# A change to a kernel

A Trainium2 kernel in raw Bass. Each change is traced through the code before it is run; then its result is given, and at the end why.

## The inputs

From the reference program:

~~~python
D_MODEL = 1024
BATCH = 1
SEQ = 512
DEPTH = 1
DEC_BATCH = 1
DEC_SEQ = 32
PAST_LEN = 1024
CHUNK = 64
N_META = 16
CONV_CH = 512
CONV_WIDTH = 31
SB_HEADS = 8
SB_HEAD_DIM = 64
SB_WIDTH = SB_HEADS * SB_HEAD_DIM
MIX_WIDTH = CONV_CH + SB_WIDTH
IN_WIDTH = 2 * CONV_CH + 3 * SB_WIDTH
Q_BLOCK = 128
N_GROUPS = 4
EXPERTS_PER_GROUP = 8
N_EXPERTS = N_GROUPS * EXPERTS_PER_GROUP
TOP_K = 2
D_EXPERT = 256
EPS = 1e-6
kernel_name = 'hymba_conformer_stickbreak_hmoe_stream'
_drawn_inputs = setup_inputs
def setup_inputs(seed: int = 0) -> dict:
    key = jax.random.key(seed)
    ks = jax.random.split(key, 24)
    f32 = jnp.float32
    nrm = lambda k, shape, s: jax.random.normal(k, shape, f32) * s
    return {
        'x_prompt': nrm(ks[0], (BATCH, SEQ, D_MODEL), 1.0),
        'x_sample': nrm(ks[1], (DEC_BATCH, DEC_SEQ, D_MODEL), 1.0),
        'cache_k': nrm(ks[2], (DEPTH, DEC_BATCH, PAST_LEN, SB_HEADS, SB_HEAD_DIM), 1.0),
        'cache_v': nrm(ks[3], (DEPTH, DEC_BATCH, PAST_LEN, SB_HEADS, SB_HEAD_DIM), 1.0),
        'cache_conv': nrm(ks[4], (DEPTH, DEC_BATCH, CONV_WIDTH - 1, CONV_CH), 0.5),
        'meta_tokens': nrm(ks[5], (N_META, D_MODEL), 1.0),
        'g_mix': 1.0 + nrm(ks[6], (DEPTH, D_MODEL), 0.02),
        'w_in': nrm(ks[7], (DEPTH, D_MODEL, IN_WIDTH), D_MODEL ** -0.5),
        'conv_w': nrm(ks[8], (DEPTH, CONV_WIDTH, CONV_CH), CONV_WIDTH ** -0.5),
        'conv_b': nrm(ks[9], (DEPTH, CONV_CH), 0.02),
        'conv_ln_g': 1.0 + nrm(ks[10], (DEPTH, CONV_CH), 0.02),
        'conv_ln_b': nrm(ks[11], (DEPTH, CONV_CH), 0.02),
        'g_sb': 1.0 + nrm(ks[12], (DEPTH, SB_WIDTH), 0.02),
        'w_out': nrm(ks[13], (DEPTH, MIX_WIDTH, D_MODEL), MIX_WIDTH ** -0.5),
        'g_ffn': 1.0 + nrm(ks[14], (DEPTH, D_MODEL), 0.02),
        'w_router_group': nrm(ks[15], (DEPTH, D_MODEL, N_GROUPS), D_MODEL ** -0.5),
        'b_router_group': nrm(ks[16], (DEPTH, N_GROUPS), 0.01),
        'w_router_expert': nrm(ks[17], (DEPTH, D_MODEL, N_EXPERTS), D_MODEL ** -0.5),
        'b_router_expert': nrm(ks[18], (DEPTH, N_EXPERTS), 0.01),
        'w_expert_in': nrm(ks[19], (DEPTH, N_EXPERTS, D_MODEL, 2 * D_EXPERT), D_MODEL ** -0.5),
        'w_expert_out': nrm(ks[20], (DEPTH, N_EXPERTS, D_EXPERT, D_MODEL), D_EXPERT ** -0.5),
        'g_final': 1.0 + nrm(ks[21], (D_MODEL,), 0.02),
    }
def setup_inputs(seed=0):
    import zlib
    import numpy as np
    out = dict(_drawn_inputs(seed))
    spreads = {}
    factors = {'conv_ln_b': 3.663,
     'g_ffn': 2.726,
     'b_router_group': 8.0,
     'b_router_expert': 4.091,
     'g_final': 2.749}
    for name, (base, spread) in spreads.items():
        noise = np.random.default_rng([zlib.crc32(name.encode()), seed]).standard_normal(out[name].shape)
        drawn = base * np.exp(spread * noise) if base else spread * noise
        out[name] = __import__('jax').numpy.asarray(drawn.astype(out[name].dtype))
    for name, factor in factors.items():
        out[name] = (out[name] * factor).astype(out[name].dtype)
    return out
~~~

## The kernel

This version passes the check below. Parts that the changes do not touch are left out, as marked.

~~~python
from contextlib import ExitStack
import concourse.bass as bass
from concourse import mybir
ALU = mybir.AluOpType
ACT = mybir.ActivationFunctionType
AX = mybir.AxisListType
F32 = mybir.dt.float32
F32R = mybir.dt.float32r
BF16 = mybir.dt.bfloat16
I32 = mybir.dt.int32
U32 = mybir.dt.uint32
P = 128
# ... lines 13 to 15 left out
NI = CC // P
HEADS, HD = 8, 64
META, SEQ, TS, PAST = 16, 512, 32, 1024
TP = META + SEQ
S0 = TP + 16
COLS = S0 + TS
HALF = COLS // 2
DENSE = TP + TS
PROJ = DENSE // 2
ROWS = [P, P, P, P, COLS - 4 * P]
# ... lines 26 to 54 left out
def build(nc, x_prompt, x_sample, cache_k, cache_v, cache_conv, meta, g_mix, w_in, conv_w, conv_b,
          ln_g, ln_b, g_sb, w_out, g_ffn, w_rg, b_rg, w_re, b_re, w_ei, w_eo, g_fin,
          y_p, y_s, nk_p, nv_p, ncv_p, nk_s, nv_s, ncv_s):
    with ExitStack() as ctx:
# ... lines 59 to 62 left out
        ps = ctx.enter_context(nc.psum_tensor("ps", [P, 8, 512], F32))
        x = sb("x", [P, NC, D])
        def sb_rounded(name, cols):
            with nc.sbuf_tensor(name, [P, cols], F32R) as t:
# ... lines 67 to 96 left out
        mixt = ht
# ... lines 98 to 102 left out
        wout = cw[:, :].rearrange("p (k n) -> p k n", k=8)
        def part(lo, n):
            return big[:, lo:lo + n]
# ... lines 106 to 128 left out
        def two(lo):
            return part(lo, 1024).rearrange("p (a t) -> p a t", a=2)
# ... lines 131 to 144 left out
        wi5 = [(slice(0, 6), lowf[:, 9216:12288].rearrange("p (k n) -> p k n", k=6)),
               (slice(6, KD), lowf[:, 6144:7168].rearrange("p (k n) -> p k n", k=2))]
# ... lines 147 to 172 left out
        def late(lo, n):
            return cw[:, 2048 + lo:2048 + lo + n]
        def early(lo, n):
            return rest[:, 1672 + lo:1672 + lo + n]
# ... lines 177 to 213 left out
        sum_banks = [slice(0, 2), slice(2, 4), slice(6, 8), slice(4, 6), slice(0, 2)]
# ... lines 215 to 253 left out
        mean_done = sem("mean_done")
        spread_done = sem("spread_done")
        dev_ready = sem("dev_ready")
# ... lines 257 to 285 left out
        co_ready = sem("co_ready")
        small_stored = sem("small_stored")
        res_done = sem("res_done")
        x2_ready = sem("x2_ready")
# ... lines 290 to 335 left out
        ssq3_ready = sem("ssq3_ready")
        yo_ready = sem("yo_ready")
        yo_stored = sem("yo_stored")
        N_CONST = 14
        EARLY_CONST = 9
        def many(qb):
            return [dict(qb=qb, i=i, n=P * qb + P, lo=512 - P * qb - P) for i in range(NI)]
        def few(unit, q0, p0, keys):
            sts = [dict(few=unit, q0=q0, p0=p0, own=True, n=32, src=kt, k0=q0, more=True)]
            for k0 in range(keys - 512, -1, -512):
                sts.append(dict(few=unit, q0=q0, p0=p0, own=False, n=512, src=ckt if unit == 0 else kt, k0=k0, more=k0 > 0))
            return sts
        new, kept = few(1, 512, 0, 512), few(0, S0, 32, PAST)
        groups = [many(0), [new[0], kept[0], new[1], kept[1], kept[2]], many(1), many(2), many(3)]
        CHUNK_OF = (0, 4, 1, 2, 3)
        order = groups[0] + [dict(ko=0)] + groups[1] + [dict(ko=1)] + groups[2] + [dict(ko=2)] + groups[3] + groups[4]
        NQ = len(order)
        steps = [st for st in order if "n" in st]
        NS = len(steps)
        for s, st in enumerate(steps):
            st["s"] = s
        for q, st in enumerate(order):
            st["q"], st["bank"] = q, 2 * ((NQ - 1 - q) % 2)
        for g, sts in enumerate(groups):
            for n, st in enumerate(sts):
                st.update(g=g, first=n == 0, last=n == len(sts) - 1)
        group_end = [sts[-1]["q"] for sts in groups]
        O_BANK = (6, 7, 6, 7, 6)
        def step_at(q):
            return order[q] if 0 <= q < NQ and "n" in order[q] else None
        def group_at(q):
            return group_end.index(q) if q in group_end else None
# ... lines 368 to 374 stand in the diff
        sums_of = lambda n: sum(not direct(m) for m in range(n))
        product_of = lambda n: part(19008 + 592 * (n % 6) if n % 6 < 4 else 15516 + 590 * (n % 6 - 4), CW)
        SHARED_SUMS = sums_of(len(shared)) + 1
        DVE_PIECES = 6
        proj_bank = lambda j: 2 * (j % 3)
        LN_ROOT = NC + NC + 1
        block = ctx.enter_context(nc.Block())
        def by_partition(t, k):
            return t.rearrange("p (q k) -> p k q", k=k)
        def each_further_tile(eng, tile, before=lambda: None):
            eng.wait_ge(ent_ready, 1)
            most = eng.value_load(cnt[0:1, NE:NE + 1], min_val=0, max_val=COLS)
            with eng.If(most > TILE):
                before()
                n = eng.alloc_register("tiles")
                eng.reg_mov(n, 0)
                with eng.Fori(0, NE) as e:
                    tokens = eng.value_load(cnt[0:1, bass.ds(e, 1)], min_val=0, max_val=COLS)
                    with eng.If(tokens > TILE):
                        tiles = eng.snap((tokens + (TILE - 1)) // TILE, min_val=2, max_val=NTILE)
                        with eng.Fori(1, tiles) as t:
                            tile(eng.snap(n, min_val=0, max_val=2 * NTILE), e, t)
                            eng.reg_add(n, n, 1)
        @block.sync
        def _(sp):
            xp = x_prompt[0]
            sp.dma_start(x[0:META, 0, :], meta).then_inc(x_loaded[0], 16)
            sp.dma_start(x[META:P, 0, :], xp[0:P - META]).then_inc(x_loaded[0], 16)
            for r, g in enumerate((g_mix, conv_b, ln_g, ln_b, g_sb)):
                lo = 0 if r == 0 else 8 + 4 * (r - 1)
                k = 8 if r == 0 else 4
                sp.dma_start(vecrow[lo:lo + k, :], g[0].rearrange("(k n) -> k n", k=k)).then_inc(vec_loaded, 16)
            w3 = w_in[0].rearrange("(k p) n -> p k n", p=P)
            def load_x(c):
                lo = P * c - META
                sp.dma_start(x[:, c, :], xp[lo:lo + P]).then_inc(x_loaded[c], 16)
# ... lines 411 to 426 left out
            for j, lo in enumerate(starts):
                if j >= WSLOTS:
                    sp.wait_ge(proj_done, j - WSLOTS + 1)
                sp.dma_start(win[j % WSLOTS], w3[:, :, lo:lo + P]).then_inc(win_loaded[j % WSLOTS], 16)
# ... lines 431 to 457 left out
            sp.dma_start(wout, w_out[0].rearrange("(k p) n -> p k n", p=P)).then_inc(wout_loaded, 16)
# ... lines 459 to 465 left out
                sp.dma_start(bias36[:, 0:NG], b_rg[0:1].broadcast_to([P, NG])).then_inc(router_loaded, 16)
                sp.dma_start(bias36[:, NG:], b_re[0:1].broadcast_to([P, NE])).then_inc(router_loaded, 16)
            def store_small():
                sp.wait_ge(co_ready, 2)
                sp.dma_start(ncv_p[0, 0], co[0][0:HIST, :]).then_inc(small_stored, 16)
                sp.dma_start(ncv_s[0, 0], co[1][0:HIST, :]).then_inc(small_stored, 16)
            def load_wi(e):
                if e >= WI_SLOTS:
                    sp.wait_ge(gu_done, (e - WI_SLOTS) // 2 + 1)
                rows = w_ei[0, e].rearrange("(p k) n -> p k n", p=P)
                if e % WI_SLOTS == 5:
                    for ks, dst in wi5:
                        sp.dma_start(dst, rows[:, ks]).then_inc(wi_loaded[5], 16)
                else:
                    sp.dma_start(wi[e % WI_SLOTS], rows).then_inc(wi_loaded[e % WI_SLOTS], 16)
            def load_one_wo(e):
                if e >= WO_SLOTS:
                    sp.wait_ge(y_done, (e - WO_SLOTS) // 2 + 1)
                sp.dma_start(wo[e % WO_SLOTS], w_eo[0, e].rearrange("(p k) n -> p k n", p=P)).then_inc(wo_loaded[e % WO_SLOTS], 16)
            def load_wo(g):
                for e in (2 * g, 2 * g + 1):
                    load_one_wo(e)
            load_router()
            load_wi(2)
            sp.wait_ge(mixb_ready, NC)
            load_wi(3)
            load_wo(1)
            load_one_wo(5)
            sp.wait_ge(mixa_ready, NI)
            load_wi(0)
            load_one_wo(0)
            store_small()
# ... lines 498 to 510 stand in the diff
            sp.wait_ge(gsub_ready, 3)
            sp.wait_ge(gathered[0], 16)
            load_wi(5)
            load_one_wo(4)
            sp.wait_ge(ent_ready, 1)
            load_one_wo(6)
            for g in range(RING, PAIRS - HALVED - 1):
                load_wi(2 * g + 1)
                load_wi(2 * g + 2)
                if g > RING:
                    load_one_wo(2 * g)
                load_one_wo(2 * g + 1)
            load_wi(2 * (PAIRS - HALVED) - 1)
            load_wo(PAIRS - HALVED - 1)
            for g in range(PAIRS - HALVED, PAIRS):
                sp.wait_ge(gu_done, (2 * g + 1 - WI_SLOTS) // 2 + 1)
                def load_part(ks, e, landed):
                    sp.dma_start(wi[e % WI_SLOTS][:, ks],
                                 w_ei[0, e].rearrange("(p k) n -> p k n", p=P)[:, ks]).then_inc(landed, 16)
                middle = 6 if g == PAIRS - 1 else KD
                for e in (2 * g, 2 * g + 1):
                    load_part(slice(0, 4), e, wi_loaded[e % WI_SLOTS])
                for e in (2 * g, 2 * g + 1):
                    load_part(slice(4, middle), e, wi_rest_loaded[e])
                if middle < KD:
                    for half in range(2):
                        load_part(slice(middle, KD), 2 * g + half, wi_end_loaded[half])
                load_wo(g)
            sp.wait_ge(y_done, PAIRS - 2)
            sp.dma_start(gfn, g_fin.rearrange("(a d) -> a d", a=1).broadcast_to([P, D])).then_inc(gfn_loaded, 16)
            def more(n, e, t):
                sp.wait_ge(more_free, n + 1)
# ... lines 543 to 551 left out
            for c in range(NC):
                for k, dst in enumerate((y0[c], y1[c])):
                    lo = k * COLS + P * c
                    sp.dma_start(dst[0:ROWS[c], :], y_dram[lo:lo + ROWS[c], :]).then_inc(y_loaded[c], 16)
# ... lines 556 to 731 left out
        def _(pe):
# ... lines 733 to 744 left out
            def values(c, between):
                w, cols = ROWS[c], slice(P * c, P * c + ROWS[c])
                if c >= 2:
                    pe.wait_ge(v_ready, c - 1 if c < 4 else c)
                if c == 0:
                    pe.wait_ge(ht_ready, 1)
                    for k in range(KD):
# ... lines 752 to 755 left out
                        mm = pe.matmul(ps[:, 4, :], ht[:, k, cols], wv[:, k, :], start=k == 0, stop=k == KD - 1,
                                       skip_group_check=True)
                elif c < NC - 1:
                    pe.wait_ge(ht_hi_ready, ROUNDED_AT[c])
                    for m, (h, wts) in enumerate(((ht_hi, wv_hi), (ht_hi, wv_lo), (ht_lo, wv_hi))):
# ... lines 761 to 764 left out
                        for k in range(KD):
                            if c == 1 and m < 2 and k % 2 == 0:
                                pe.wait_ge((w_hi_ready, w_lo_ready)[m], k // 2 + 1)
                            mm = pe.matmul(ps[:, 4 + c % 2, :], h[:, k, cols], wts[:, k, :],
                                           start=m == 0 and k == 0, stop=m == 2 and k == KD - 1, skip_group_check=True)
                else:
                    pe.wait_ge(ht_ready, c + 1)
                    for k in range(KD):
                        for n in range(2):
                            mm = pe.matmul(ps[w * n:w * n + w, 4 + n, 0:CC // 2], ht[:, k, cols],
                                           wv[:, k, CC // 2 * n:CC // 2 * n + CC // 2], start=k == 0, stop=k == KD - 1,
                                           skip_group_check=True)
# ... lines 777 to 795 left out
            def product(j, half, k, w, h, first, last):
                cols = slice(PROJ * half, PROJ * half + PROJ)
                return pe.matmul(ps[:, proj_bank(j) + half, 0:PROJ], w[:, k, :], h[:, k, cols], start=first, stop=last,
                                 skip_group_check=True)
# ... lines 800 to 850 left out
            def scores(st):
                bank_free(st["q"])
                bank, n = st["bank"], st["n"]
                if "qb" in st:
# ... lines 855 to 858 left out
                    for a in range(2):
                        mm = pe.matmul(ps[:, bank + a, n - P:n], identb[:, :], later[:, :], start=False, stop=True,
                                       skip_group_check=True)
# ... lines 862 to 867 left out
                for i in range(NI):
                    for a in range(2):
                        mm = pe.matmul(ps[32 * i:32 * i + 32, bank + a, 0:n], qt[64 * a:64 * a + 64, i, q0:q0 + 32],
                                       st["src"][64 * a:64 * a + 64, i, k0:k0 + n], start=True, stop=True, skip_group_check=True)
                if st["own"]:
                    for i in range(NI):
                        r = slice(32 * i, 32 * i + 32)
                        for a in range(2):
                            mm = pe.matmul(ps[r, bank + a, 0:n], identb[r, r], later[r, r], start=False, stop=True,
                                           skip_group_check=True)
# ... lines 878 to 893 left out
            def weigh(st):
                s, g, n, w = st["s"], st["g"], st["n"], wtt[st["s"] % 2]
                pe.wait_ge(wtt_ready, s + 1)
                if st["first"]:
# ... lines 898 to 901 left out
                if "qb" in st:
                    for a in range(2):
                        h = 2 * st["i"] + a
                        for b in range(n // P):
                            mm = pe.matmul(ps[:, O_BANK[g], 64 * h:64 * h + 64], w[:, a, P * b:P * b + P],
                                           v[:, b, 64 * h:64 * h + 64], start=h == 0 and b == 0, stop=True, skip_group_check=True)
# ... lines 908 to 913 left out
                for b in range(max(1, n // P)):
                    r = slice(st["p0"], st["p0"] + n) if st["own"] else slice(0, P)
                    vals = v[r, 4, :] if st["own"] else (cv if st["src"] is ckt else v)[:, st["k0"] // P + b, :]
                    for a in range(2):
                        for i in range(NI):
                            h = 2 * i + a
                            o = P * st["few"] + 64 * a
                            mm = pe.matmul(ps[32 * i:32 * i + 32, O_BANK[g], o:o + 64], w[r, a, P * b + 32 * i:P * b + 32 * i + 32],
                                           vals[:, 64 * h:64 * h + 64], start=st["first"] and a == 0, stop=True, skip_group_check=True)
# ... lines 923 to 933 left out
                bank_free(st["q"])
                for c in ((0, 1), (2, 3), (4,))[st["ko"]]:
                    w = ROWS[c]
                    for i in range(NI):
                        mm = pe.transpose(ps[0:w, st["bank"] + c % 2, P * i:P * i + P], kt[:, i, P * c:P * c + w], ident[:, :])
                mm.then_inc(ko_turned, 1)
            def mean():
                pe.wait_ge(w_ready, NS - 1)
                pe.wait_ge(sums_ready, 1)
                for half in range(2):
                    mm = pe.matmul(ps[:, MEAN_BANK + half, 0:HALF], nones[:, :], ysum[:, HALF * half:HALF * half + HALF],
                                   start=True, stop=True)
                mm.then_inc(mean_done, 1)
            def variance():
                pe.wait_ge(w_ready, NS)
                pe.wait_ge(sums_ready, 2)
                for c in range(NC):
                    lo = min(P * c, COLS - P)
                    mm = pe.matmul(ps[:, LN_BANK, c:c + 1], sqsum[:, lo:lo + P], nones[:, 0:1],
                                   start=c == 0, stop=True, skip_group_check=True)
                mm.then_inc(var_done, 1)
            def spread():
                pe.wait_ge(rstd_ready, LN_ROOT)
                for c in range(NC):
                    w = ROWS[c]
                    mm = pe.matmul(ps[:, LN_BANK + c // 4, P * (c % 4):P * (c % 4) + w], ln_stat[:, c:c + 1].broadcast_to([P, P]),
                                   ident[:, P - w:P], start=c % 4 == 0, stop=True, skip_group_check=True)
                mm.then_inc(spread_done, 1)
            def turn_co():
                pe.wait_ge(norm_ready, 2)
                for b, lo in enumerate((US - HIST, US + TS)):
                    for i in range(NI):
# ... lines 966 to 973 stand in the diff
                    elif k == NI:
                        pe.wait_ge(mixb_ready, mixed(c))
                if w < P:
# ... lines 977 to 983 stand in the diff
                for n in ns:
                    for k in ks:
# ... lines 986 to 992 stand in the diff
            pe.wait_ge(v_ready, NC + 1)
            for q in range(NQ + SUM_LAG):
                if q < NQ:
                    if step_at(q):
                        scores(step_at(q))
                    else:
                        turn_ko(order[q])
                if q == 0:
                    pe.wait_ge(ck_loaded, 16)
                    turn_ck(0)
                elif q == 1:
                    turn_ck(1)
                    turn_ck(2)
                elif q == 2:
                    turn_ck(3)
                if step_at(q - TURN_LAG):
                    turn_weights(step_at(q - TURN_LAG))
                if step_at(q - SUM_LAG):
                    weigh(step_at(q - SUM_LAG))
                if group_at(q - OUT_LAG) is not None:
                    turn_out(group_at(q - OUT_LAG))
                if q == NQ:
                    mean()
            pe.wait_ge(wtt_ready, NS)
            pe.wait_ge(wout_loaded, 16)
            project(0, LATE[0:4])
            variance()
            pe.wait_ge(dev_ready, NI)
            project(1, LATE[0:4])
            for g in range(len(groups)):
                if group_end[g] + OUT_LAG >= NQ + SUM_LAG:
                    turn_out(g)
            spread()
            pe.wait_ge(mixb_ready, NC)
            project(2, LATE[0:4])
            def turn_h2(c):
                w = ROWS[c]
                pe.wait_ge(h2_ready, c + 1)
# ... lines 1031 to 1037 stand in the diff
                    if c == NC - 1 and k == KD // 2 - 1:
                        mm.then_inc(h2_turned, 1)
                mm.then_inc(h2_turned, 1)
# ... lines 1041 to 1046 stand in the diff
                pe.wait_ge(h2t_ready, c + 1)
                for k in range(KD):
                    if c == NC - 1 and k == KD // 2:
                        pe.wait_ge(h2t_ready, NC + 1)
                    mm = pe.matmul(ps[0:w, 4 + c % 2, 0:36], h2t[c % 2][:, k, 0:w], wrt[:, k, :],
                                   start=k == 0, stop=k == KD - 1, skip_group_check=True)
                mm.then_inc(logit_done, 1)
            def positions(c):
                w = ROWS[c]
                pe.wait_ge(picks_ready, c + 1)
                for a in range(c + 1):
                    r = ROWS[a]
                    mm = pe.matmul(ps[0:w, 4 + c % 2, 64:64 + NE], (tril if a == c else onesb)[0:r, 0:w],
                                   mb[0:r, NE * a:NE * a + NE], start=a == 0, stop=a == c, skip_group_check=True)
                mm.then_inc(pos_done, 1)
            def totals():
                pe.wait_ge(x2_ready, NC + 1)
                for c in range(NC):
                    w = ROWS[c]
                    mm = pe.matmul(ps[:, 5, 0:NE], onesb[0:w, :], mb[0:w, NE * c:NE * c + NE],
                                   start=c == 0, stop=c == NC - 1, skip_group_check=True)
                mm.then_inc(pos_done, 1)
            def table(c):
                w = ROWS[c]
                pe.wait_ge(places_ready, c + 1)
                pe.wait_ge(entries_ready, c + 1)
                if c == 0:
                    pe.wait_ge(x2_ready, NC + 1)
                for half in range(2):
                    for k in range(2):
                        mm = pe.matmul(ps[TILE * half:TILE * half + TILE, 6, 0:2 * PAIRS], place[c][0:w, k, :],
                                       entry[c][0:w, k].rearrange("p f (g h) -> p h f g", h=2)[:, half],
                                       start=k == 0 and c == 0, stop=k == 1 and c == NC - 1, skip_group_check=True)
                if c == NC - 1:
                    mm.then_inc(tab_summed, 1)
            def gate_table():
                pe.wait_ge(gentry_ready, NC)
                for c in range(NC):
                    w = ROWS[c]
                    for half in range(2):
                        for k in range(2):
                            mm = pe.matmul(ps[TILE * half:TILE * half + TILE, 7, 0:PAIRS], place[c][0:w, k, :],
                                           gentry[c][0:w, k].rearrange("p (g h) -> p h g", h=2)[:, half],
                                           start=k == 0 and c == 0, stop=k == 1 and c == NC - 1, skip_group_check=True)
                mm.then_inc(gates_summed, 1)
            def busy(n):
                for _ in range(n):
# ... lines 1094 to 1099 stand in the diff
            pe.wait_ge(x2_ready, 2)
            logits(0)
# ... lines 1102 to 1115 stand in the diff
            busy(6)
            logits(3)
            turn_h2(4)
            logits(4)
            positions(3)
            for c in range(2):
                table(c)
            positions(4)
            for c in range(2, NC):
                table(c)
            totals()
            busy(WARM)
            def turn(g):
                if g == 1:
                    pe.wait_ge(gathered_second, 16)
                else:
                    pe.wait_ge(gathered[0], 16 * (g if g else 1))
                if g >= 1:
                    pe.wait_ge(xt_ready, g)
                for k in range(KD):
                    mm = pe.transpose(ps[:, k // 4, P * (k % 4):P * (k % 4) + P], xg_of(g)[:, P * k:P * k + P], ident[:, :])
                mm.then_inc(xg_turned, 1)
            def gate_up(g):
                for e in (2 * g, 2 * g + 1):
                    pe.wait_ge(wi_loaded[e % WI_SLOTS], (e // WI_SLOTS * 16 + 16) * (2 if e % WI_SLOTS == 5 else 1))
                pe.wait_ge(xt_ready, g + 1)
                if g == 2:
                    pe.wait_ge(tab_ready, 2)
                if g >= RING:
                    pe.wait_ge(act_ready, g - RING + 1)
                for k in range(KD):
                    if g >= PAIRS - HALVED and k == KD // 2:
# ... lines 1148 to 1152 left out
                    for half in range(2):
                        mm = pe.matmul(ps[TILE * half:TILE * half + TILE, gu_bank(g), :],
                                       xt[:, k, TILE * half:TILE * half + TILE], wi_at(2 * g + half, k),
                                       start=k == 0, stop=k == KD - 1, skip_group_check=True)
# ... lines 1157 to 1164 left out
            def down(g):
# ... lines 1166 to 1172 left out
                for m in range(2):
                    for k in range(2):
                        for half in range(2):
                            mm = pe.matmul(ps[TILE * half:TILE * half + TILE, 4 + m, :],
                                           gact_t[:, k, TILE * half:TILE * half + TILE],
                                           wo[(2 * g + half) % WO_SLOTS][:, k, 512 * m:512 * m + 512], start=k == 0, stop=k == 1,
                                           skip_group_check=True)
# ... lines 1180 to 1217 left out
            def sum_in(c, n, lhs, rhs, first):
                w = ROWS[c]
                lo = w * n if w < P else 0
                b = range(8)[sum_banks[c]][n]
                return pe.matmul(ps[lo:lo + w, b, :], lhs, rhs[:, 512 * n:512 * n + 512], start=first, stop=not first,
                                 skip_group_check=True)
# ... lines 1224 to 1253 left out
        def _(act):
# ... lines 1255 to 1300 left out
            def copy_padded(dst, j, scale):
                b = proj_bank(j)
                for lo, n, src in ((0, PROJ, ps[:, b, 0:PROJ]), (PROJ, S0 - PROJ, ps[:, b + 1, 0:S0 - PROJ]),
                                   (S0, TS, ps[:, b + 1, TP - PROJ:PROJ])):
                    ins = act.activation(dst[:, lo:lo + n], src, ACT.Copy, scale=scale)
# ... lines 1306 to 1371 left out
            def copy_weights(st):
# ... lines 1373 to 1376 left out
                r = slice(st["p0"], st["p0"] + n) if n < P else slice(0, P)
# ... lines 1378 to 1394 left out
            def deviation_square(i):
                act.wait_ge(dev_ready, i + 1)
# ... lines 1397 to 1415 left out
            for i in range(NI):
                act.activation(mixt[:, i, :], yc[:, i, :], ACT.Silu, bias=vt[:, 16 + i:17 + i],
# ... lines 1418 to 1430 left out
            def sumsq_x2(c):
                w = ROWS[c]
                act.wait_ge(x2_ready, c + 1)
# ... lines 1434 to 1439 left out
                act.wait_ge(x2_ready, NC + 1)
# ... lines 1441 to 1492 left out
        def _(dve):
            chain = [0]
            rooted = [0]
            def halves(t):
                return t.rearrange("p (a t) -> p a t", a=2)
# ... lines 1498 to 1521 left out
            def high_part(c):
                cols = slice(P * c, P * c + ROWS[c])
                dve.wait_ge(ht_ready, c + 1)
                if c < NC - 1:
                    dve.tensor_copy(ht_hi[:, :, cols], ht[:, :, cols]).then_inc(ht_hi_ready, 1)
# ... lines 1527 to 1529 left out
            def low_part(c):
                cols = slice(P * c, P * c + ROWS[c])
# ... lines 1532 to 1534 left out
                if c < NC - 1:
                    dve.tensor_tensor(ht_lo[:, :, cols], ht[:, :, cols], ht_hi[:, :, cols].bitcast(F32), ALU.subtract).then_inc(ht_lo_ready, 1)
                    return
                for lo, n, src in ((P * c, TP - P * c, P * c), (TP, 16, S0), (TP + 16, 16, S0 + 16)):
                    ins = dve.tensor_tensor(ht_lo[:, :, lo:lo + n], ht[:, :, src:src + n], ht_hi[:, :, lo:lo + n].bitcast(F32), ALU.subtract)
                    if lo < TP + 16:
# ... lines 1541 to 1571 left out
            def tap(i, j):
# ... lines 1573 to 1576 left out
                else:
                    dve.wait_ge(tap_done, n)
                    if j == TAPS - 1:
                        for dst, lo, w_cols in ((yc[:, i, 0:TP], 0, TP), (yc[:, i, S0:COLS], US, TS)):
                            dve.scalar_tensor_tensor(dst, src[:, lo:lo + w_cols], w, acc[:, lo:lo + w_cols], ALU.mult,
# ... lines 1582 to 1587 left out
            def shared_in():
                dve.wait_ge(tap_done, tapped[0])
                dve.wait_ge(pool_tap_done, TAPS - SHARED_FROM - 1)
                for dst, lo, n in ((yc[:, 0, 0:TP], 0, TP), (yc[:, 0, S0:COLS], US, TS)):
                    dve.tensor_tensor(dst, conv[:, 0, lo:lo + n], acc[:, lo:lo + n], ALU.add).then_inc(yc_ready, 1)
# ... lines 1593 to 1624 left out
            def deviations():
                dve.wait_ge(mean_done, 1)
                for i in range(NI):
                    dve.scalar_tensor_tensor(halves(yc[:, i, :]), ps[:, MEAN_BANK:MEAN_BANK + 2, 0:HALF], 1.0 / CC,
                                             halves(yc[:, i, :]), ALU.mult, ALU.add).then_inc(dev_ready, 1)
            def variances():
                dve.wait_ge(var_done, 1)
                dve.tensor_scalar(ln_stat, ps[:, LN_BANK, 0:NC], -1.0 / CC, EPS, ALU.mult, ALU.add).then_inc(var_ready, 1)
            def normed():
                dve.wait_ge(spread_done, 1)
                dve.wait_ge(devsq_ready, NI)
                for lo, n, bank in ((0, 512, LN_BANK), (512, COLS - 512, LN_BANK + 1)):
                    dve.tensor_tensor(yc[:, :, lo:lo + n], ps[:, bank, 0:n].unsqueeze(1).broadcast_to([P, NI, n]),
                                      yc[:, :, lo:lo + n], ALU.mult).then_inc(norm_ready, 1)
            def weights(st):
# ... lines 1640 to 1652 left out
                if "qb" in st and n >= 384:
                    for a in range(2):
                        scan(a)
                        ins = taken(slice(a, a + 1))
# ... lines 1657 to 1676 left out
                taken(slice(0, 2)).then_inc(w_ready, 1)
# ... lines 1678 to 1690 left out
            def outputs_in(g):
                dve.wait_ge(o_turned, g + 1)
                if g == 1:
                    for unit in range(2):
                        lo = 512 + 32 * (1 - unit)
                        ins = dve.tensor_tensor(mixt[:, NI:2 * NI, lo:lo + 32],
                                                ps[:, O_BANK[g], P * unit:P * unit + P].rearrange("p (i t) -> p i t", i=NI),
                                                vt[:, 20:24].unsqueeze(2).broadcast_to([P, NI, 32]), ALU.mult)
                else:
                    c = CHUNK_OF[g]
                    ins = dve.tensor_tensor(mixt[:, NI:2 * NI, P * c:P * c + P],
# ... lines 1702 to 1704 left out
            def copy_co(b):
                dve.wait_ge(co_turned, b + 1)
                dve.tensor_copy(co[b][0:HIST, :], ps[0:HIST, b, :]).then_inc(co_ready, 1)
# ... lines 1708 to 1716 left out
                    head_means(group_at(q - MEANS_LAG))
                if group_at(q - OUT_LAG) is not None:
                    outputs_in(group_at(q - OUT_LAG))
            carried = [0, 0]
            for q in range(NQ):
                if group_at(q - NORM_LAG) is not None:
                    heads_normed(group_at(q - NORM_LAG))
                if step_at(q):
                    weights(step_at(q))
                    if q in (0, 1):
                        copy_ck(2 * q + 1)
                ended(q)
            deviations()
            for q in range(NQ, group_end[-1] + MEANS_LAG):
                if group_at(q - NORM_LAG) is not None:
                    heads_normed(group_at(q - NORM_LAG))
                ended(q)
            dve.wait_ge(devsq_ready, NI)
            summed(sqsum, lnsq)
            head_means(NC - 1)
            heads_normed(NC - 1)
            variances()
            outputs_in(NC - 1)
            normed()
            rooted[0] = NC + NC + 1
            copy_co(0)
            copy_co(1)
            def wide(t, n):
                return t.unsqueeze(2).broadcast_to([P, NC, n])
            def c3(t):
                return t.rearrange("p (c n) -> p c n", c=NC)
            def residual(c):
# ... lines 1749 to 1757 stand in the diff
            def normed_h2(c):
                w = ROWS[c]
                h = h2[c % 2][0:w, :]
                if c >= 2:
                    dve.wait_ge(h2_turned, c - 1)
                    dve.wait_ge(h2_stored[c % 2], 16 * (c // 2))
                def times_gain(ks):
                    return dve.tensor_tensor(h.rearrange("p (k q) -> p k q", k=KD)[:, ks], by_partition(x[0:w, c, :], KD)[:, ks],
                                             by_partition(gff[0:w, :], KD)[:, ks], ALU.mult)
                dve.wait_ge(x2_ready, c + 1 if w == P else NC + 1)
                link(times_gain(slice(0, KD // 2)))
                dve.wait_ge(ssq2_ready, c + 1)
                if w == P:
                    dve.tensor_scalar(stat[0:w, 32 + c:33 + c], stat[0:w, 8 + c:9 + c], 1.0 / D, EPS, ALU.mult, ALU.add).then_inc(var_ready, 1)
                else:
                    link(dve.tensor_scalar(stat[0:w, 8 + c:9 + c], stat[0:w, 8 + c:9 + c], 1.0 / D, EPS, ALU.mult, ALU.add))
                    dve.wait_ge(ssq2_ready, c + 2)
                    dve.scalar_tensor_tensor(stat[0:w, 32 + c:33 + c], stat[0:w, 45:46], 1.0 / D, stat[0:w, 8 + c:9 + c],
                                             ALU.mult, ALU.add).then_inc(var_ready, 1)
                link(times_gain(slice(KD // 2, KD)))
# ... lines 1778 to 1783 stand in the diff
                dve.wait_ge(logit_done, c + 1)
                link(dve.tensor_tensor(lg[0:w, c, :], ps[0:w, 4 + c % 2, 0:36], bias36[0:w, :], ALU.add))
                link(dve.tensor_reduce(gmax[0:w, c:c + 1], lgg, AX.X, ALU.max))
                link(dve.scalar_tensor_tensor(gscore[0:w], lgg, gmax[0:w, c:c + 1], fall4[0:w], ALU.is_equal, ALU.mult))
                link(dve.tensor_reduce(gfirst[0:w], gscore[0:w], AX.X, ALU.max))
                link(dve.tensor_scalar(gother[0:w], gscore[0:w], gfirst[0:w], 1.0, ALU.is_equal, ALU.subtract))
                le3 = lge.rearrange("p (g e) -> p g e", g=NG)
                link(dve.scalar_tensor_tensor(le3, gother[0:w].unsqueeze(2).broadcast_to([w, NG, EPG]), -NEG, le3,
                                              ALU.mult, ALU.add))
                link(dve.max(top8[0:w, c, :], lge))
                link(dve.max_index(at8[0:w, :], top8[0:w, c, :], lge))
                link(dve.tensor_scalar(picked[0:w, :], at8[0:w, 0:2], beyond[0:w, c:c + 1], None, ALU.add))
                link(dve.tensor_tensor(pick[c][0:w], io32[0:w].unsqueeze(1).broadcast_to([w, 2, NE]),
                                       picked[0:w].unsqueeze(2).broadcast_to([w, 2, NE]), ALU.is_equal))
                dve.tensor_tensor(mb[0:w, NE * c:NE * c + NE], pick[c][0:w, 0, :], pick[c][0:w, 1, :], ALU.add).then_inc(picks_ready, 1)
            def place_at(c):
                w = ROWS[c]
                dve.wait_ge(pos_done, c + 1)
                pos = ps[0:w, 4 + c % 2, 64:64 + NE]
                if c < 2:
                    for k in range(2):
                        link(dve.tensor_tensor(few32[0:w], pos, pick[c][0:w, k, :], ALU.mult))
                        ins = dve.tensor_reduce(at[0:w, c, k:k + 1], few32[0:w], AX.X, ALU.add)
                        if k == 0:
                            link(ins)
                else:
                    t = tmp[0:w, 0:2 * NE].rearrange("p (k e) -> p k e", k=2)
                    link(dve.tensor_tensor(t, pos.unsqueeze(1).broadcast_to([w, 2, NE]), pick[c][0:w], ALU.mult))
                    ins = dve.tensor_reduce(at[0:w, c, :], t, AX.X, ALU.add)
                ins.then_inc(at_ready, 1)
                dve.wait_ge(at_ready, c + 1)
            def places(c):
                w = ROWS[c]
                dve.tensor_tensor(place[c][0:w], iotile[0:w].unsqueeze(1).broadcast_to([w, 2, TILE]),
                                  at[0:w, c, :].unsqueeze(2).broadcast_to([w, 2, TILE]), ALU.is_equal).then_inc(places_ready, 1)
            def entries(c):
                w = ROWS[c]
                dve.tensor_tensor(entry[c][0:w], pick[c][0:w].unsqueeze(2).broadcast_to([w, 2, 2, NE]),
                                  low2[0:w, c].unsqueeze(3).broadcast_to([w, 2, 2, NE]), ALU.mult).then_inc(entries_ready, 1)
            dve.wait_ge(router_loaded, 16 * 5)
            residual(0)
            dve.wait_ge(zero_ready, EARLY_CONST)
            link(dve.tensor_scalar(beyond, colid, float(TP), BIGF, ALU.is_ge, ALU.mult))
            link(dve.scalar_tensor_tensor(beyond, colid, float(S0), beyond, ALU.is_lt, ALU.mult))
# ... lines 1828 to 1833 stand in the diff
            normed_h2(2)
            choose(0)
            choose(1)
            place_at(0)
            residual(3)
            place_at(1)
            normed_h2(3)
            choose(2)
            residual(4)
            normed_h2(4)
            place_at(2)
            choose(3)
            for c in range(2):
                places(c)
                entries(c)
            choose(4)
            place_at(3)
            for c in range(2, 4):
                places(c)
                entries(c)
            entries(4)
            place_at(4)
            places(4)
            dve.tensor_tensor(c3(gex), lg[:, :, 0:NG], wide(gmax, NG), ALU.subtract).then_inc(gsub_ready, 1)
            m1, m2 = top8[:, :, 0], top8[:, :, 1]
            gsum, esum, t0, e2, pg, p1, p2 = (sm[:, 5 * k:5 * k + 5] for k in range(7))
            g12 = sm[:, 40:40 + 2 * NC].rearrange("p (c k) -> p c k", c=NC)
            dve.tensor_tensor(e2, m2, m1, ALU.subtract).then_inc(gsub_ready, 1)
            dve.tensor_tensor(c3(ex), lg[:, :, NG:NG + NE], m1.unsqueeze(2).broadcast_to([P, NC, NE]), ALU.subtract).then_inc(gsub_ready, 1)
            dve.wait_ge(tab_summed, 1)
            sums2 = ps[:, 6, 0:2 * PAIRS].rearrange("p (f g) -> p g f", f=2)
            dve.tensor_scalar(rows_of, sums2, BIGF, None, ALU.add).then_inc(tab_ready, 1)
            link(dve.tensor_scalar(last_rows, sums2[:, PAIRS - 1, 0:1], BIGF, None, ALU.add))
# ... lines 1867 to 1942 left out
            def add_experts(c):
# ... lines 1944 to 1946 left out
                if w == P:
                    dve.tensor_tensor(halves(x[:, c, :]), halves(y0[c]), ps[:, sum_banks[c], :], ALU.add).then_inc(sum_ready, 1)
                    return
                for n in range(2):
                    cols = slice(512 * n, 512 * n + 512)
                    ins = dve.tensor_tensor(x[0:w, c, cols], y0[c][0:w, cols], ps[w * n:w * n + w, range(8)[sum_banks[c]][n], :], ALU.add)
# ... lines 1953 to 2005 left out
~~~

## The check

Each version is built for the chip and then run in the instruction-level simulator with its race detector on. The run must end, and the outputs must be finite and agree with the reference within bounds. A version can fail by a data race, a semaphore race, a deadlock, NaN or inf, wrong values, a read of memory that it has not written, or a refusal by the build. The simulator fills memory that was never written with NaN and refuses most reads of bytes that still belong to an earlier tile.

## Change 1, to the kernel above

~~~diff
--- before.py
+++ after.py
@@ -368,7 +368,7 @@
         def mixed(c):
             return CHUNK_OF.index(c) + 1
         OUT_BANK = (4, 2, 6, 2, 6)
-        MEAN_BANK, LN_BANK = 2, 0
+        MEAN_BANK, LN_BANK, LATE_BANK = 2, 0, {3: 0, 4: 4}
         acc = ps[:, 6:8, :].rearrange("p b n -> p (b n)")[:, 0:CW]
         shared = [(0, j) for j in range(SHARED_FROM, TAPS)] + [(1, j) for j in range(TAPS)]
         direct = lambda n: shared[n] in ((0, SHARED_FROM), (1, 0))
@@ -498,13 +498,14 @@
             load_wi(1)
             sp.wait_ge(small_stored, 16 * 8)
             load_one_wo(1)
+            sp.wait_ge(mean_done, 3)
+            load_wi(6)
             for c in range(NC):
                 if c == 4:
                     sp.wait_ge(res_done, NC)
                     load_wi(4)
                 sp.wait_ge(h2_ready, c + 1)
                 sp.dma_start(h2_dram[P * c:P * c + ROWS[c], :], h2[c % 2][0:ROWS[c], :]).then_inc(h2_stored[c % 2], 16)
-            load_wi(6)
             sp.wait_ge(logit_done, NC)
             sp.wait_ge(h2_stored[0], 16 * 3)
             sp.wait_ge(h2_stored[1], 16 * 2)
@@ -966,8 +967,20 @@
                         mm = pe.transpose(ps[0:HIST, b, P * i:P * i + P], u[:, i, lo:lo + HIST], ident[:, :])
                     mm.then_inc(co_turned, 1)
             LATE = (4, 5, 6, 7, 0, 1, 2, 3)
+            def project_late(c):
+                w = ROWS[c]
+                if c == 3:
+                    pe.wait_ge(co_ready, 2)
+                else:
+                    pe.wait_ge(x2_ready, 1)
+                for k in LATE[0:4]:
+                    for n in range(2):
+                        lo = w * n if w < P else 0
+                        mm = pe.matmul(ps[lo:lo + w, LATE_BANK[c] + n, :], mixt[:, k, P * c:P * c + w], wout[:, k, 512 * n:512 * n + 512],
+                                       start=k == LATE[0], stop=k == LATE[3], skip_group_check=True)
+                mm.then_inc(mean_done, 1)
             def project(c, ks, ns=(0, 1)):
-                w = ROWS[c]
+                w, first = ROWS[c], LATE[0 if c < 3 else 4]
                 def ready(k):
                     if k < NI and c == 0:
                         pe.wait_ge(mixa_ready, k + 1)
@@ -977,7 +990,7 @@
                     for k in ks:
                         for n in ns:
                             mm = pe.matmul(ps[w * n:w * n + w, OUT_BANK[c] + n, :], mixt[:, k, P * c:P * c + w],
-                                           wout[:, k, 512 * n:512 * n + 512], start=k == LATE[0], stop=k == LATE[-1],
+                                           wout[:, k, 512 * n:512 * n + 512], start=k == first, stop=k == LATE[-1],
                                            skip_group_check=True)
                     mm.then_inc(res_done, 1)
                     return
@@ -986,7 +999,7 @@
                         if n == ns[0]:
                             ready(k)
                         mm = pe.matmul(ps[0:w, OUT_BANK[c] + n, :], mixt[:, k, P * c:P * c + w],
-                                       wout[:, k, 512 * n:512 * n + 512], start=k == LATE[0], stop=k == LATE[-1],
+                                       wout[:, k, 512 * n:512 * n + 512], start=k == first, stop=k == LATE[-1],
                                        skip_group_check=True)
                 if ks[-1] == LATE[-1] and ns[-1] == 1:
                     mm.then_inc(res_done, 1)
@@ -1031,7 +1044,7 @@
                 if c >= 1:
                     pe.wait_ge(h2t_ready, c)
                 else:
-                    pe.wait_ge(co_ready, 2)
+                    pe.wait_ge(dev_ready, NI + 1)
                 pt = ps[:, 0:2, :].rearrange("p b (k t) -> p (b k) t", t=P)
                 for k in range(KD):
                     mm = pe.transpose(pt[:, k, 0:w], h2[c % 2][0:w, P * k:P * k + P], ident[0:w, 0:w])
@@ -1041,6 +1054,7 @@
             def logits(c):
                 if c == 0:
                     pe.wait_ge(router_loaded, 16 * 5)
+                    pe.wait_ge(dev_ready, NI + 3)
                 if c >= 2:
                     pe.wait_ge(at_ready, c - 1)
                 w = ROWS[c]
@@ -1094,6 +1108,8 @@
                     pe.matmul(ps[:, 2, 0:P], ident[:, :], ident[:, :], start=True, stop=True)
             turn_co()
             project(0, LATE[4:])
+            project_late(3)
+            project_late(4)
             project(1, LATE[4:])
             turn_h2(0)
             project(2, LATE[4:], (0,))
@@ -1102,14 +1118,14 @@
             turn_h2(1)
             project(2, LATE[4:], (1,))
             logits(1)
-            project(3, LATE, (0,))
+            project(3, LATE[4:], (0,))
             turn_h2(2)
             positions(0)
-            project(3, LATE, (1,))
+            project(3, LATE[4:], (1,))
             positions(1)
             logits(2)
             pe.wait_ge(x2_ready, 3)
-            project(4, LATE)
+            project(4, LATE[4:])
             turn_h2(3)
             positions(2)
             pe.wait_ge(x2_ready, 4)
@@ -1749,9 +1765,12 @@
                 w = ROWS[c]
                 dve.wait_ge(res_done, c + 1)
                 if w == P:
+                    if c == 3:
+                        dve.wait_ge(dev_ready, NI + 1)
                     dve.tensor_tensor(x[0:w, c, :].rearrange("p (a n) -> p a n", a=2), x[0:w, c, :].rearrange("p (a n) -> p a n", a=2),
                                       ps[0:w, OUT_BANK[c]:OUT_BANK[c] + 2, :], ALU.add).then_inc(x2_ready, 1)
                 else:
+                    dve.wait_ge(dev_ready, NI + 3)
                     for n in range(2):
                         cols = slice(512 * n, 512 * n + 512)
                         dve.tensor_tensor(x[0:w, c, cols], x[0:w, c, cols], ps[w * n:w * n + w, OUT_BANK[c] + n, :], ALU.add).then_inc(x2_ready, 1)
@@ -1778,6 +1797,17 @@
                 rooted[0] += 1
                 dve.wait_ge(rstd_ready, rooted[0])
                 dve.tensor_scalar(h, h, stat[0:w, 32 + c:33 + c], None, ALU.mult).then_inc(h2_ready, 1)
+            def residual_late(c):
+                w = ROWS[c]
+                dve.wait_ge(mean_done, c - 1)
+                if w == P:
+                    dve.tensor_tensor(halves(x[0:w, c, :]), halves(x[0:w, c, :]), ps[0:w, LATE_BANK[c]:LATE_BANK[c] + 2, :],
+                                      ALU.add).then_inc(dev_ready, 1)
+                    return
+                for n in range(2):
+                    cols = slice(512 * n, 512 * n + 512)
+                    dve.tensor_tensor(x[0:w, c, cols], x[0:w, c, cols], ps[w * n:w * n + w, LATE_BANK[c] + n, :],
+                                      ALU.add).then_inc(dev_ready, 1)
             def choose(c):
                 w = ROWS[c]
                 lgg, lge = lg[0:w, c, 0:NG], lg[0:w, c, NG:NG + NE]
@@ -1828,6 +1858,8 @@
             link(dve.tensor_scalar(low2.rearrange("p c k f -> p c (k f)"), wide(colid, 4), -BIGF, None, ALU.add))
             link(dve.tensor_scalar(low2[:, :, 1, 1], low2[:, :, 1, 1], float(COLS), None, ALU.add))
             normed_h2(0)
+            residual_late(3)
+            residual_late(4)
             residual(1)
             normed_h2(1)
             residual(2)
~~~

### Trace

1. Hunks in diff order.
- Constants: `LATE_BANK` is {3: 0, 4: 4}, so chunk 3 uses banks 0-1 and chunk 4 uses banks 4-5.
- Sync: `load_wi(6)` moves ahead of the h2 stores, behind `sp.wait_ge(mean_done, 3)`.
- PE: new `project_late(c)` multiplies k 4..7 and increments `mean_done`. `project` gets `first`, which is 4 for c<3 and 0 for c=3,4.
- `turn_h2(0)`: the wait changes from `co_ready` 2 to `dev_ready` NI+1. `logits(0)`: adds a wait on `dev_ready` NI+3.
- PE order: late 3 and late 4 follow `project(0, LATE[4:])`; projects 3 and 4 shrink to k 0..3.
- DVE: `residual` adds `dev_ready` waits; new `residual_late` runs after `normed_h2(0)`.

2. Shapes. S0 = 528+16 = 544 and COLS = 576, so ROWS[4] = 64. `project_late(3)` writes `ps[0:128, 0..1, :]`, 512 fp32 each, one bank per matmul. `project_late(4)` has lo = 0 and 64: partitions 0-63 of bank 4 and 64-127 of bank 5. Outputs start at 0 or 64, and lhsT is 128 by 64. These are legal, with the same shapes as `project(4)`.

3. Accumulation flags. `project_late`: start at k=4, stop at k=7, each (bank, partition) region started once. `project(0..2)`: first = 4, started in the early call; the later call has k 0..3 with no start, so it adds. `project(3, LATE[4:], (0,))`: k=0 starts bank 2, and k=3 equals LATE[-1]. The (1,) call does so in bank 3. `project(4, LATE[4:])` starts at k=0 in banks 6 and 7. Does a late start clear an open group? At that moment chunk 1 is open in 2-3 and chunk 2 in 6-7; chunk 0 in 4-5 is already finished. The Trainium skill's PSUM page says that `first_mm` clears only the bank of the output, on the quadrants written. Banks 0-1 and 4-5 hold no open group.

4. Sum for chunk 3: x gets k 4..7 from `residual_late(3)`, then k 0..3 from `residual(3)`. Each of the eight k appears once. Chunk 4 is the same. Only the rounding order differs.

5. Operand readiness. Chunks 3 and 4 at k 4..7 come from `outputs_in`. Does PE wait for them, given that `ready(4)` no longer runs for c=3? PE executes `pe.wait_ge(mixb_ready, NC)` before `project(2, LATE[0:4])`, ahead of both new calls, so all five groups are in. For k 0..3 the c=0 path of `project(0, LATE[4:])` waits `mixa_ready` up to 4. `wout_loaded` 16 is also waited for earlier.

6. Banks 0-1. The last users are `turn_co` (PE write) and `copy_co` (DVE read, `co_ready` +1 each). `project_late(3)` waits `co_ready` 2. `residual_late(3)` waits `mean_done` 3-1 = 2. The next PE write is `turn_h2(0)`, behind `dev_ready` 5. `dev_ready` starts at NI = 4 from `deviations`, and `residual_late(3)` makes it 5, so the write follows the read. The dropped `co_ready` wait still stands earlier on the same queue, in `project_late(3)`.

7. Banks 4-5. `residual(0)` reads them and increments `x2_ready` to 1; `project_late(4)` waits for 1. It then brings `mean_done` to 3. `residual_late(4)` waits 4-1 = 3 and does two adds, `dev_ready` 6 and 7. The next PE writer is `logits(0)` in bank 4, with `pe.wait_ge(dev_ready, NI + 3)` = 7. `positions(0)` and `logits(1)` come later in PE order. Between late 4 and `logits(0)` PE touches 2-3 (`project(1)`), 0-1 (`turn_h2(0)`) and bank 6 (`project(2, …, (0,))`). No unordered pair appears.

8. `mean_done` values. `mean()` gives 1, late 3 gives 2, late 4 gives 3, all on PE matmuls, which the skill's TensorE page says complete in program order. `deviations` waits 1; later increments cannot stand in for the first. Likewise all `dev_ready` increments are from DVE in order: 4 deviations, then 1, then 2. ACT's `dev_ready, i + 1` and PE's `dev_ready, NI` refer to the first four. Can 7 be reached with either late add unfinished? Seven increments exist in total, so 7 requires all. Can 5 be met by `residual_late(4)` first? DVE is strict FIFO, and both the earlier wait and the issue order put `residual_late(3)` first.

9. x in SBUF. `residual_late(3)` writes x[:,3], and `residual(3)` reads and writes it after an explicit `dev_ready` 5. `residual(4)` waits 7. The same-engine read-after-write therefore has its semaphore wait. The two column halves of chunk 4 are disjoint. `sumsq_x2(c)` on ACT waits `x2_ready`, c+1 first, with a wait for NC+1 printed for the last chunk; late adds do not touch `x2_ready`, so its count stays 1,2,3,4,5,6. `sumsq_x2(3)` at 4 follows `residual(3)`.

10. DVE operands: `halves(x[0:w, c, :])` is two-dimensional, giving [128,2,512], matching `ps[0:w, 0:2, :]`. One input is PSUM, one SBUF, output fp32 SBUF. For chunk 4 the PSUM input at partition 64 with x at partition 0 is the form of `residual(4)`; there is only one SBUF tensor input, so the cross-quadrant hang does not apply.

11. Cycle check. PE: project(0) → late 3 (`co_ready` 2) → late 4 (`x2_ready` 1) → project(1) → `turn_h2(0)` (`h2_ready` 1, `dev_ready` 5) → … → `logits(0)` (`x2_ready` 2, 7). DVE: copy_co, residual(0) (`res_done` 1), normed_h2(0), late 3, late 4, residual(1) (`res_done` 2). DVE needs `res_done` 1 before PE needs `x2_ready` 1, and `normed_h2(0)` needs ACT's statistics and `rstd_ready`. residual(1) needs project(1), which stands ahead of `turn_h2(0)`. No cycle.

12. Sync queue: the wait for `mean_done` 3 now precedes the first h2 store. Does anything on the way to 3 need an h2 store? `h2_stored` is first needed by `normed_h2(2)`. The router loads that `residual(0)` needs are issued earlier by `load_router()`. `small_stored` is already waited for above. Does `load_wi(6)` itself wait on `gu_done`? In the passing order it stood before `sp.wait_ge(gathered[0], 16)`, the wait for the gather whose data `gate_up` needs; slot 6 is likely a first use.

13. What bytes does `wi[6]` occupy? Its definition is left out. The slot is 8·512 = 4096 columns; `wout` is `cw`, 8·1024 columns, whose k 4..7 half is also 4096 columns. After late 4 (`mean_done` 3) no later matmul reads k 4..7: projects 0, 1, 2 read them earlier on PE and the remaining calls use `LATE[4:]`. If the slot is that half, the wait closes it. If it held `wout` k 0..3 or anything used by `normed_h2`, it would race; the printed lines do not show this. `load_wi(4)` keeps its `res_done` NC wait.

14. `busy` writes bank 2. The `busy(6)` call comes after `x2_ready` 4, hence after `residual(3)` read banks 2-3. `project(3)` starts in bank 2 after `x2_ready` 2, and `project(4)` in 6-7 after `x2_ready` 3. These are unchanged.

15. Weighing. No printed place fails. The riskiest new access is the early DMA into `wi[6]`, closed by `sp.wait_ge(mean_done, 3)` provided the slot is the upper half of `wout`. The riskiest PSUM reuse is `logits(0)` in bank 4, closed by the `dev_ready` NI+3 wait. The forecast is a pass, with the residual risk being a data race on the unseen slot.

Verdict before the run: it passes the check (chance of passing: 85 in 100).

### Result

The version passed the check.

## Why change 1 passed

A near version deadlocked:

~~~text
DeadlockException: Deadlock detected!
simulate(): machine quiescent with 53 timeline(s) still parked — deadlock:
  core 0 I-163: parked on SemWait { wait: SyncWait { sync_type: semaphore, id: 161, ant_name: Some("mean_done"), wait_mode: sem_ge_imm, wait_value: Some(3), wait_reg: None }, receive_overhead_ns: 0 }
  core 0 I-2590: parked on SemWait { wait: SyncWait { sync_type: semaphore, id: 199, ant_name: Some("x2_ready"), wait_mode: sem_ge_imm, wait_value: Some(1), wait_reg: None }, receive_overhead_ns: 29 }
[cut]
~~~

From that version to this one:

~~~diff
--- before.py
+++ after.py
@@ -1766,5 +1766,6 @@
                 dve.wait_ge(res_done, c + 1)
                 if w == P:
-                    dve.wait_ge(dev_ready, NI + 1)
+                    if c == 3:
+                        dve.wait_ge(dev_ready, NI + 1)
                     dve.tensor_tensor(x[0:w, c, :].rearrange("p (a n) -> p a n", a=2), x[0:w, c, :].rearrange("p (a n) -> p a n", a=2),
                                       ps[0:w, OUT_BANK[c]:OUT_BANK[c] + 2, :], ALU.add).then_inc(x2_ready, 1)
~~~

The easiest place to break is the DVE queue's own order. `residual_late(3)` raises `dev_ready` from NI to NI + 1 only after `residual(0)` and `normed_h2(0)` on the same in-order queue. A `residual(0)` that waits for NI + 1 therefore waits for an increment issued behind it. The guard `if c == 3:` prevents this: only `residual(3)`, issued after both late adds, takes the wait, which orders its read of `x[:, 3]` after the late add's write.

The near version lacks the guard, so every full chunk waits, chunk 0 included. Its first `x2_ready` increment never comes. The message shows one instruction parked on `x2_ready` at 1, which fits `pe.wait_ge(x2_ready, 1)` in `project_late(4)` and also `act.wait_ge(x2_ready, c + 1)` in `sumsq_x2(0)`, and one parked on `mean_done` at 3, likely `sp.wait_ge(mean_done, 3)`. The third `mean_done` increment belongs to `project_late(4)`, so both follow from `residual(0)`. The printed part does not show the DVE wait; the code gives it.

The deciding rule comes from the code and the in-order DVE queue: a wait must not precede, on its own queue, the only increment that can meet it.

In this version the banks are also handed over: `dev_ready` NI + 1 before `turn_h2(0)` writes banks 0 and 1, and NI + 3 before `logits(0)` writes bank 4.

On a chip. No chip run of this version is shown, and a pass in the simulator leaves that open.

The trace in hindsight. The forecast was right. Step 11 decided it: it runs DVE as `residual(0)` on `res_done` 1 alone, then the late adds, then `residual(1)`, and finds no cycle. It never quotes `if c == 3:`, the line that makes this true, and step 15 names other accesses as the riskiest. Steps 8 and 9 recount correctly: 4 + 1 + 2 = 7 increments of `dev_ready`, and six of `x2_ready`. Step 12 infers from the earlier passing order that slot 6 is a first use, since `WI_SLOTS` is left out, and step 13 rests on the unprinted place of `wi[6]`. The pass settles both doubts for the simulator: the run ended and no race was reported on that load.

To carry over. When a shared helper gains a semaphore wait meant for one chunk, run the engine's own queue for every earlier call of the helper and check that none precedes the increment it would then need.
